# A change to a kernel

A Trainium2 kernel in raw Bass. Each change is traced through the code before it is run; then its result is given, and at the end why.

## The inputs

From the reference program:

~~~python
D_MODEL = 1024
BATCH = 1
SEQ = 512
DEPTH = 1
CHUNK = 64
MIX_WIDTH = D_MODEL
HG_WIDTH = MIX_WIDTH // 2
CONV_WIDTH = MIX_WIDTH - HG_WIDTH
HG_EXPAND = 128
HG_HEADS = HG_WIDTH // HG_EXPAND
HG_DK = HG_EXPAND
HG_DV = HG_WIDTH // HG_HEADS
CONV_K = 3
N_MEM = 256
XA_HEADS = 4
XA_HEAD_DIM = D_MODEL // XA_HEADS
D_FF = ((8 * D_MODEL // 3 + 255) // 256) * 256
IN_COLS = 4 * HG_WIDTH + 3 * CONV_WIDTH
EPS = 1e-6
kernel_name = "hymba_hgrn2_shortconv_macaron_block"
_drawn_inputs = setup_inputs
def setup_inputs(seed: int = 0) -> dict:
    key = jax.random.key(seed)
    ks = iter(jax.random.split(key, 32))
    def nrm(shape, scale):
        return jax.random.normal(next(ks), shape, jnp.float32) * scale
    def gain(shape):
        return 1.0 + nrm(shape, 0.02)
    L = DEPTH
    return {
        "x": nrm((BATCH, SEQ, D_MODEL), 1.0),
        "mem": nrm((BATCH, N_MEM, D_MODEL), 1.0),
        "ffn1_norm": gain((L, D_MODEL)),
        "ffn1_w_gu": nrm((L, D_MODEL, 2 * D_FF), D_MODEL ** -0.5),
        "ffn1_w_down": nrm((L, D_FF, D_MODEL), D_FF ** -0.5),
        "mix_norm": gain((L, D_MODEL)),
        "w_in": nrm((L, D_MODEL, IN_COLS), D_MODEL ** -0.5),
        "lb_logits": nrm((DEPTH + 1, HG_WIDTH), 0.5),
        "hg_norm": gain((L, HG_DV)),
        "conv_w": nrm((L, CONV_K, CONV_WIDTH), CONV_K ** -0.5),
        "conv_norm": gain((L, CONV_WIDTH)),
        "w_out": nrm((L, MIX_WIDTH, D_MODEL), MIX_WIDTH ** -0.5),
        "xa_norm": gain((L, D_MODEL)),
        "mem_norm": gain((L, D_MODEL)),
        "xa_wq": nrm((L, D_MODEL, D_MODEL), D_MODEL ** -0.5),
        "xa_wkv": nrm((L, D_MODEL, 2 * D_MODEL), D_MODEL ** -0.5),
        "xa_wo": nrm((L, D_MODEL, D_MODEL), D_MODEL ** -0.5),
        "ffn2_norm": gain((L, D_MODEL)),
        "ffn2_w_gu": nrm((L, D_MODEL, 2 * D_FF), D_MODEL ** -0.5),
        "ffn2_w_down": nrm((L, D_FF, D_MODEL), D_FF ** -0.5),
        "final_norm": gain((D_MODEL,)),
    }
def setup_inputs(seed=0):
    import zlib
    import numpy as np
    out = dict(_drawn_inputs(seed))
    spreads = {}
    factors = {'ffn1_norm': 5.079,
     'lb_logits': 3.118,
     'hg_norm': 8.0,
     'conv_norm': 4.782,
     'xa_norm': 8.0,
     'mem_norm': 8.0,
     'ffn2_norm': 8.0,
     'final_norm': 2.952}
    for name, (base, spread) in spreads.items():
        noise = np.random.default_rng([zlib.crc32(name.encode()), seed]).standard_normal(out[name].shape)
        drawn = base * np.exp(spread * noise) if base else spread * noise
        out[name] = __import__('jax').numpy.asarray(drawn.astype(out[name].dtype))
    for name, factor in factors.items():
        out[name] = (out[name] * factor).astype(out[name].dtype)
    return out
~~~

## The kernel

This version passes the check below. Parts that the changes do not touch are left out, as marked.

~~~python
import concourse.bass as bass
from concourse import mybir
from contextlib import ExitStack
D = 1024
T = 512
KC = D // 128
FF = 2816
FC = FF // 128
HEADS = 4
CC = 4
M = 256
XH = 4
CHUNK = 64
NCH = T // CHUNK
TT = T // 128
EPS = 1e-6
HALVES = [slice(0, T // 2), slice(T // 2, T)]
SLOTS = 4
UNIT = 1024
DOWN_SPLIT = [8, 8, 6]
LEVELS = [32, 16, 8, 4, 2, 1]
NL = len(LEVELS) + 1
MASK_COLS = 64 * len(LEVELS) + 128
U_FFN1 = 0
N_UP = 2 * FC
N_DOWN = KC * len(DOWN_SPLIT)
U_DOWN1 = U_FFN1 + N_UP
U_MIX = U_DOWN1 + N_DOWN
MIX_SLOTS = [("f", 0), ("q", 0), ("v", 0), ("v", 1), ("v", 2), ("v", 3),
# ... lines 30 to 32 left out
U_WOUT = U_MIX + len(MIX_SLOTS)
U_KT = U_WOUT + KC
XA_ORDER = [("q", 0), ("q", 1), ("vx", 0), ("S", 0), ("vx", 1), ("q", 2), ("T", 0), ("q", 3), ("O", 0),
            ("q", 4), ("S", 1), ("q", 5), ("q", 6), ("T", 1), ("S", 2), ("q", 7), ("O", 1), ("T", 2), ("S", 3), ("O", 2)]
XA_OWN = XA_ORDER.index(("T", 2))
XU = {}
# ... lines 39 to 43 left out
U_WO = _u
U_FFN2 = U_WO + KC
U_DOWN2 = U_FFN2 + N_UP
NU = U_DOWN2 + N_DOWN
PRE = 6
ST = 14
OLD = 4
P_UNIT = 2 * (PRE + ST)
Q = T // 2
NF = PRE + ST
TILES = 26 + NF
PARAMS = {}
# ... lines 56 to 60 left out
NPAR = _at
HEAD_START = [1, 7, 12, 17]
HEAD_STEPS = [("A", 0), ("L", 0), ("L", 1), ("L", 2), ("K", 0), ("Q", 0), ("S", 0), ("O", 0), ("N", 0)]
STEPS = [[(kind, h, a) for h in range(HEADS) for r, (kind, a) in enumerate(HEAD_STEPS)
# ... lines 65 to 67 left out
def block_kernel(nc, w_all, x_t, mem_t, params, consts_mask, ident_d, out):
# ... lines 69 to 71 left out
    ALU = mybir.AluOpType
    ACT = mybir.ActivationFunctionType
    AX = mybir.AxisListType
    MULT, ADD, SUB = ALU.mult, ALU.add, ALU.subtract
    ctx = ExitStack()
    with ctx:
        def sb(name, shape, dt=f32, where=ctx):
            return where.enter_context(nc.sbuf_tensor(name, shape, dt))
        def sem(name):
            return ctx.enter_context(nc.semaphore(name))
        raw = sb("raw", [128, SLOTS, UNIT])
        wh = sb("wh", [128, SLOTS, UNIT], f32r)
        wl = sb("wl", [128, SLOTS, UNIT], f32r)
        x = sb("x", [128, KC, T])
        xh = sb("xh", [128, KC, T], f32r)
        xl = sb("xl", [128, KC, T], f32r)
        rstd = sb("rstd", [128, T])
        acc = sb("acc", [128, T])
        sq = sb("sq", [128, 2, T])
        gbuf = sb("gbuf", [128, 2, T])
        ubuf = sb("ubuf", [128, 2, T])
        convV, lf = ubuf[:, 0, :], ubuf[:, 1, :]
        half_tanh = gbuf[:, 0, :]
        ones = sb("ones", [128, 128])
        ident = sb("ident", [128, 128])
        masks = sb("masks", [128, MASK_COLS], u8)
        par = sb("par", [128, NPAR])
        lbs = sb("lbs", [128, 8, HEADS])
        few = sb("few", [128, 2])
        eps, one = few[:, 0:1], few[:, 1:2]
        cols = sb("cols", [128, TT])
        ffn_mem = ExitStack()
        zf = sb("zf", [128, TILES * T], f32, ffn_mem)
        ffn_mem.close()
        zr = sb("zr", [128, TILES * T], f32r, ffn_mem)
        ffn_mem.close()
        def tiles(z, first, n=1):
            return z[:, first * T:(first + n) * T]
        def by_k(ap):
            return ap.rearrange("p (k t) -> p k t", k=4)
# ... lines 112 to 117 left out
        HID = 26
        xn = tiles(zf, HID + NF - KC, KC).rearrange("p (k t) -> p k t", k=KC)
        def hid(j):
            if j < NF:
                return tiles(zr, j), tiles(zr, HID + j)
            return tiles(zr, NF + 2 * (j - NF)), tiles(zr, NF + 2 * (j - NF) + 1)
        cat_h = sb("cat_h", [128, KC, T], f32r)
        cat_l = sb("cat_l", [128, KC, T], f32r)
        mix_mem = ExitStack()
# ... lines 127 to 129 left out
        V = sb("V", [128, TT, 512], f32, mix_mem)
        b = sb("b", [128, T], f32, mix_mem)
        restart = sb("restart", [128, T], f32, mix_mem)
        X = sb("X", [128, 2, T], f32, mix_mem)
        attn = sb("attn", [128, TT, 128], f32, mix_mem)
        eb = sb("eb", [128, T], f32, mix_mem)
        kd = sb("kd", [128, T], f32, mix_mem)
        kdT = sb("kdT", [128, TT, 128], f32, mix_mem)
        S = sb("S", [128, NCH - 1, 128], f32, mix_mem)
        osq = sb("osq", [128, T], f32, mix_mem)
        onrm = sb("onrm", [128, T], f32, mix_mem)[:, :]
        convC = sb("convC", [128, T], f32, mix_mem)
        convU = sb("convU", [128, 2 + T], f32, mix_mem)
        convO = sb("convO", [128, CC, T], f32, mix_mem)
        mix_mem.close()
        xa_mem = ExitStack()
        kv_mem = ExitStack()
        memf = sb("memf", [128, KC, M], f32, kv_mem)
        mh = sb("mh", [128, KC, M], f32r, kv_mem)
        ml = sb("ml", [128, KC, M], f32r, kv_mem)
# ... lines 150 to 162 left out
        P = ubuf[:, :, :].rearrange("p a t -> p (a t)").rearrange("p (t m) -> p t m", m=M)
        xa_mem.close()
        bank = [ctx.enter_context(nc.psum_tensor(f"bank{i}", [128, 512], f32)) for i in range(4)]
        score_bank = [ctx.enter_context(nc.psum_tensor(f"score{i}", [128, 512], f32)) for i in range(2)]
        o_bank = ctx.enter_context(nc.psum_tensor("o_bank", [128, 512], f32))
        n_bank = ctx.enter_context(nc.psum_tensor("n_bank", [128, 512], f32))
# ... lines 169 to 197 left out
        sq_added = sem("sq_added")
        acc_clear = sem("acc_clear")
        n_done = sem("n_done")
# ... lines 201 to 206 left out
        consts_ready = sem("consts_ready")
# ... lines 208 to 226 left out
        osq_ready = sem("osq_ready")
        cat_new = sem("cat_new")
        cat_hi = sem("cat_hi")
        cat_lo = sem("cat_lo")
# ... lines 231 to 236 left out
        q_hi = sem("q_hi")
        q_lo = sem("q_lo")
        xs_done = sem("xs_done")
        xmax_ready = sem("xmax_ready")
        p_exp = sem("p_exp")
        up_added = [sem(f"up_added{i}") for i in range(2)]
        a22_loaded = [sem(f"a22_loaded{i}") for i in range(2)]
        x_old = sem("x_old")
        xn_new = sem("xn_new")
        xn_hi = sem("xn_hi")
        xn_lo = sem("xn_lo")
        t_new = sem("t_new")
        t_hi = sem("t_hi")
        t_lo = sem("t_lo")
        r1_done = sem("r1_done")
        r3_done = sem("r3_done")
        r4_done = sem("r4_done")
        r5_done = sem("r5_done")
        r6_done = sem("r6_done")
# ... lines 256 to 271 left out
        def pcol(name, i):
            return par[:, PARAMS[name] + i:PARAMS[name] + i + 1]
        DIFFS = len(LEVELS) + 1
        EXPS = DIFFS + 1
        FN = {s_: i for i, s_ in enumerate([s_ for s_ in MIX_SLOTS if s_[0] in "qfg"])}
        SN = {s_: i for i, s_ in enumerate([s_ for s_ in MIX_SLOTS if s_[0] in "qg"])}
        G_UP1 = 0
        G_DOWN1 = G_UP1 + N_UP
        G_MIX = G_DOWN1 + KC
# ... lines 281 to 290 left out
        G_V = SLOT_GROUP[MIX_SLOTS.index(("v", 0))]
        G_WOUT = g
        G_KT = G_WOUT + KC
# ... lines 294 to 298 left out
        G_WO = g
        G_UP2 = G_WO + KC
        G_DOWN2 = G_UP2 + N_UP
        X_GROUP = [None, G_DOWN1, G_WOUT, G_WO, G_DOWN2]
        Q_X0, Q_X1, Q_CONV, Q_X2, Q_X3, Q_X4 = 0, 8, 16, 20, 28, 36
        n_uses = ["ffn1", "mix", "mixcol"]
        for steps_ in STEPS:
            n_uses += [(kind, h) for kind, h, _ in steps_ if kind in ("Q", "S", "N")]
        n_uses += ["conv", "mem", "xa"]
        n_uses += [(kind, i) for kind, i in XA_ORDER + [("T", 3), ("O", 3)] if kind in ("T", "O")]
        n_uses += ["ffn2", "final"]
        N = {n: i for i, n in enumerate(n_uses)}
        roots = [n for n in n_uses if isinstance(n, str) or n[0] == "N"]
        R = {n: i for i, n in enumerate(roots)}
        def score_no(h, a):
            return NL * h + a
        block = ctx.enter_context(nc.Block())
        @block.sync
        def _(sp):
            for k in range(KC):
                sp.dma_start(x[:, k, :], x_t[k, :, :]).then_inc(x_loaded[k], 16)
                if k == 0:
# ... lines 321 to 328 left out
            def whole(first, last):
                with sp.Fori(first // SLOTS, last // SLOTS) as i:
                    for c in range(SLOTS):
                        sp.wait_ge(lo_ready, i * SLOTS + (c - SLOTS + 1))
                        sp.dma_start(raw[:, c, :], w_all[bass.ds(i * SLOTS + c, 1), :, :].rearrange("a p n -> p (a n)"))\
                          .then_inc(raw_loaded[c], 16)
# ... lines 335 to 363 left out
            def lo(slot):
                for k in range(0, KC, 2):
                    two = slice(128 * k, 128 * k + 256)
                    ins = nc.gpsimd.tensor_tensor(wl[:, slot, two], raw[:, slot, two], wh[:, slot, two].bitcast(f32), SUB)
                ins.then_inc(lo_ready, 1)
            def whole(first, last):
                with pool.Fori(first // SLOTS, last // SLOTS) as i:
                    for c in range(SLOTS):
                        pool.wait_ge(hi_ready, i * SLOTS + (c + 1))
                        lo(c)
            def add_up(u0, which, j):
                p = j % 2
                u = u0 + 2 * (PRE + j) + 1
                pool.wait_ge(raw_loaded[u % SLOTS], u // SLOTS * 16)
                pool.dma_start(raw[:, 2 * p + 1, :], w_all[u, :, :], accum_op=ADD).then_inc(up_added[p], 16)
            def pairs(u0, which):
                for j in range(ST):
                    add_up(u0, which, j)
                pool.wait_ge(lo_ready, u0 + P_UNIT)
# ... lines 383 to 387 left out
        def _(act):
            def hi(u):
                slot = u % SLOTS
                act.wait_ge(raw_loaded[slot], u // SLOTS * 16)
                act.wait_ge(unit_used, u + 1 - SLOTS)
                nc.scalar.activation(wh[:, slot, :], raw[:, slot, :], ACT.Copy).then_inc(hi_ready, 1)
            def ahead(u):
                if u + SLOTS < NU:
                    hi(u + SLOTS)
            def ahead_loop(first, i4, c):
                u = first + c + SLOTS
                slot = u % SLOTS
                act.wait_ge(raw_loaded[slot], i4 * (16 // SLOTS) + 16 * (u // SLOTS))
                act.wait_ge(unit_used, i4 + (u + 1 - SLOTS))
                nc.scalar.activation(wh[:, slot, :], raw[:, slot, :], ACT.Copy).then_inc(hi_ready, 1)
            def square(src, n):
                if n >= 2:
                    act.wait_ge(sq_added, n - 1)
                nc.scalar.activation(sq[:, n % 2, :], src, ACT.Square).then_inc(sq_ready, 1)
            def new_x(phase, m, qn, split=True, i=None):
                xs = x[:, m, :] if i is None else x[:, bass.ds(i * 4 + m, 1), :].rearrange("p a t -> p (a t)")
                if i is None:
                    act.wait_ge(group_read, X_GROUP[phase] + m + 5)
                if split:
# ... lines 412 to 414 left out
                    else:
                        dst = xh[:, bass.ds(i * 4 + m, 1), :].rearrange("p a t -> p (a t)")
                        gcol = par[:, bass.ds(i * 4 + (gain[name] + m), 1)]
                    nc.scalar.activation(dst, xs, ACT.Copy, scale=gcol).then_inc(x_hi, 1)
                if i is None and qn + m >= 2:
                    act.wait_ge(sq_added, qn + m - 1)
                nc.scalar.activation(sq[:, (qn + m) % 2, :], xs, ACT.Square).then_inc(sq_ready, 1)
            own = [0]
            def link(ins):
                own[0] += 1
                ins.then_inc(act_step, 1)
                act.wait_ge(act_step, own[0])
            def inverse_root(name, dst, src, width):
                if name not in ("ffn1", "mixcol"):
                    act.preload_act_table_set("natural_log_exp_and_others")
                act.wait_ge(n_done, N[name] + 1)
                link(nc.scalar.activation(dst, src, ACT.Ln, bias=eps, scale=1.0 / width))
                nc.scalar.activation(dst, dst, ACT.Exp, scale=-0.5).then_inc(rms_ready, 1)
            def ffn(norm, which):
                u0, g0, hb = (U_FFN1, G_UP1, 0) if which == 0 else (U_FFN2, G_UP2, FC)
                n0 = ST * which
                def silu(j):
                    act.wait_ge(group_read, g0 + 2 * j + 5)
                    nc.scalar.activation(gbuf[:, j % 2, :], gbuf[:, j % 2, :], ACT.Silu).then_inc(silu_ready, 1)
                def silu_new(j):
                    act.wait_ge(unit_used, u0 + 2 * j + 1)
                    if j < OLD + 2:
                        act.wait_ge(hid_new, OLD * which + j - 1)
                    nc.scalar.activation(gbuf[:, j % 2, :], bank[(g0 + 2 * j) % 4][:, :], ACT.Silu).then_inc(silu_ready, 1)
                def x_split(i):
                    act.wait_ge(xn_new, KC * which + 2 * i + 2)
                    if i < 3:
                        act.wait_ge(x_old, (KC - 1) * which + 2 * i + 2)
                    else:
                        act.wait_ge(unit_used, u0 + 2 * OLD)
                    nc.scalar.activation(xh[:, 2 * i:2 * i + 2, :], xn[:, 2 * i:2 * i + 2, :], ACT.Copy).then_inc(xn_hi, 1)
                def t_split(o):
                    act.wait_ge(t_new, 4 * which + o + 1)
                    nc.scalar.activation(t_h[o], t_f[o], ACT.Copy).then_inc(t_hi, 1)
                def a22_split(p, at, used):
                    act.wait_ge(a22_loaded[p], at)
                    act.wait_ge(unit_used, used)
                    nc.scalar.activation(a22_h[p], a22[p], ACT.Copy).then_inc(a22_hi, 1)
                def g2_split(u, at, used):
                    slot = u % SLOTS
                    act.wait_ge(up_added[slot // 2], at)
                    act.wait_ge(unit_used, used)
                    nc.scalar.activation(wh[:, slot, :], raw[:, slot, :], ACT.Copy).then_inc(hi_ready, 1)
# ... lines 463 to 491 left out
                def hid_split(n):
                    if n == NF // 2 - 1:
                        act.wait_ge(group_read, g0 + P_UNIT + 4)
                    nc.scalar.activation(tiles(zr, 2 * n, 2), tiles(zf, HID + 2 * n, 2), ACT.Copy).then_inc(hid_hi, 2)
                def hid_last(j):
                    act.wait_ge(group_read, g0 + 2 * j + 2 + 4)
                    nc.scalar.activation(hid(j)[0], ubuf[:, j % 2, :], ACT.Copy).then_inc(hid_hi, 1)
# ... lines 499 to 586 left out
            square(x[:, KC - 1, :], Q_X0 + KC - 1)
            act.wait_ge(consts_ready, 3)
            act.wait_ge(lb_diff, 1)
            nc.scalar.activation(lbs[:, 1:3, :], lbs[:, 1:3, :], ACT.Exp).then_inc(lb_exp, 1)
            ffn("ffn1", 0)
            def decays(h, a):
                for l in (2 * a, 2 * a + 1):
                    act.wait_ge(diff_ready, DIFFS * h + l + 1)
                    nc.scalar.activation(X[:, l % 2, :], X[:, l % 2, :], ACT.Exp).then_inc(exp_ready, 1)
            def step(kind, h, a):
# ... lines 597 to 605 left out
                if kind == "L" and (h, a) != (0, 0):
                    decays(h, a)
                if kind == "K":
                    act.wait_ge(diff_ready, DIFFS * (h + 1))
                    nc.scalar.activation(kd[:, :], kd[:, :], ACT.Exp).then_inc(exp_ready, 1)
                    nc.scalar.activation(eb[:, :], b[:, :], ACT.Exp).then_inc(exp_ready, 1)
                if kind == "O":
                    act.wait_ge(o_done, h + 1)
                    nc.scalar.activation(osq[:, :], o_bank[:, :], ACT.Square).then_inc(osq_ready, 1)
                if kind == "N":
                    inverse_root(("N", h), osq[:, :], n_bank[:, :], 128)
                    act.wait_ge(cat_new, h + 1)
                    nc.scalar.activation(cat_h[:, h, :], onrm, ACT.Copy).then_inc(cat_hi, 1)
            for at, (kind, c) in enumerate(MIX_SLOTS):
                if at == 0:
                    inverse_root("mix", rstd[:, :], n_bank[:, :], D)
                if at == 1:
                    inverse_root("mixcol", cols[:, :], n_bank[:, 0:TT], D)
                if kind in "qfg":
# ... lines 625 to 634 left out
                if at == len(MIX_SLOTS) - 2:
                    act.wait_ge(cat_lo, HEADS)
                    act.dma_start(memf[:, :, :], mem_t).then_inc(mem_loaded, 16)
                if kind == "B":
# ... lines 639 to 641 left out
            for c in range(CC):
                act.wait_ge(cat_new, HEADS + c + 1)
                nc.scalar.activation(cat_h[:, HEADS + c, :], convO[:, c, :], ACT.Copy).then_inc(cat_hi, 1)
            act.wait_ge(mem_loaded, 16)
            for k in range(KC):
                if k >= 2:
                    act.wait_ge(msq_added, k)
                nc.scalar.activation(msq[:, k % 2, :], memf[:, k, :], ACT.Square).then_inc(msq_ready, 1)
            for m in range(KC):
                ahead(U_WOUT + m)
                if m == 1:
                    inverse_root("mem", rstd[:, 0:M], n_bank[:, 0:M], D)
                new_x(2, m, Q_X2)
                for k in range(2 * (m - 2), 2 * (m - 1)) if 2 <= m < 6 else ():
                    act.wait_ge(mem_norm, k + 1)
                    nc.scalar.activation(mh[:, k, :], memf[:, k, :], ACT.Copy).then_inc(mem_hi, 1)
            for g in range(KC):
                ahead(U_KT + g)
                if g == 3:
                    inverse_root("xa", rstd[:, :], n_bank[:, :], D)
                act.wait_ge(unit_used, U_KT + g + 1)
                nc.scalar.activation(kTh[:, g, :], bank[(G_KT + g) % 4][:, 0:M], ACT.Copy).then_inc(kv_hi, 1)
            for kind, i in XA_ORDER + [("T", 3), ("O", 3)]:
                if kind == "q":
                    act.wait_ge(group_read, XG["q", i] + 5)
                    nc.scalar.activation(qhl[:, (i // 2) % 2, 0, i % 2, :], gbuf[:, i % 2, :], ACT.Copy)\
                        .then_inc(q_hi, 1)
                    ahead(XU["q", i])
                if kind == "vx":
# ... lines 671 to 673 left out
                    for t in range(2):
                        nc.scalar.activation(vxh[:, t, 512 * i:512 * i + 512], bank[(XG["vx", i] + t) % 4][:, :],
                                             ACT.Copy).then_inc(kv_hi, 1)
                if kind == "S":
                    act.wait_ge(xmax_ready, i + 1)
                    if i > 0:
                        act.wait_ge(n_done, N["T", i - 1] + 1)
                    for t in range(TT):
                        nc.scalar.activation(P[:, t, :], score_bank[t // 2][:, (t % 2) * M:(t % 2 + 1) * M], ACT.Exp,
# ... lines 683 to 688 left out
                if kind == "O":
                    act.wait_ge(n_done, N["O", i] + 1)
                    for d, bk in enumerate((o_bank, n_bank)):
                        nc.scalar.activation(cat_h[:, 2 * i + d, :], bk[:, :], ACT.Copy).then_inc(cat_hi, 1)
            for m in range(KC):
                ahead(U_WO + m)
                new_x(3, m, Q_X3)
            ffn("ffn2", 1)
            act.preload_act_table_set("natural_log_exp_and_others")
            act.wait_ge(sq_added, Q_X4 + KC - 2)
            for h, bk in enumerate((n_bank, o_bank)):
                act.wait_ge(x_half, h + 1)
                nc.scalar.activation(sq[:, 1, HALVES[h]], x[:, KC - 1, HALVES[h]], ACT.Square).then_inc(sq_half, 1)
                act.wait_ge(n_done, N["final"] + h + 1)
                link(nc.scalar.activation(rstd[:, HALVES[h]], bk[:, HALVES[h]], ACT.Ln, bias=eps, scale=1.0 / D))
                nc.scalar.activation(rstd[:, HALVES[h]], rstd[:, HALVES[h]], ACT.Exp, scale=-0.5).then_inc(rms_ready, 1)
        @block.vector
        def _(dve):
            steps = [0]
            def link(ins):
                steps[0] += 1
                ins.then_inc(dve_step, 1)
                dve.wait_ge(dve_step, steps[0])
                return ins
            V_ = nc.vector
            V_.memset(ones[:, :], 1.0).then_inc(consts_ready, 1)
            V_.memset(one, 1.0).then_inc(consts_ready, 1)
            V_.memset(eps, EPS).then_inc(consts_ready, 1)
            link(V_.memset(acc[:, :], 0.0))
            V_.memset(rstd[:, :], 0.0).then_inc(group_read, 4)
            V_.memset(cols[:, :], 0.0).then_inc(c21_read, 2)
            dve.wait_ge(piece_loaded[0], 16)
            V_.tensor_copy(wh[:, :, 0:128], raw[:, :, 0:128]).then_inc(first_hi, 1)
            dve.wait_ge(par_loaded, 16)
            l0 = par[:, PARAMS["lb"]:PARAMS["lb"] + HEADS]
            l1 = par[:, PARAMS["lb"] + HEADS:PARAMS["lb"] + 2 * HEADS]
            link(V_.tensor_tensor(lbs[:, 0, :], l0, l1, ALU.max))
            V_.tensor_tensor(lbs[:, 1, :], l0, lbs[:, 0, :], SUB)
            V_.tensor_tensor(lbs[:, 2, :], l1, lbs[:, 0, :], SUB).then_inc(lb_diff, 1)
            def chunk_lo(phase, m, qn, i=None, split=True):
                off = 0 if i is None else i * 4
                if split:
# ... lines 731 to 736 left out
                    dve.wait_ge(x_hi, off + (KC * phase + m + 1))
                    V_.scalar_tensor_tensor(out=dl, in0=xs, scalar=gcol, in1=dh.bitcast(f32), op0=MULT, op1=SUB)\
                        .then_inc(x_lo, 1)
                add_squares(qn + m, off)
            def add_squares(n, off=0):
                dve.wait_ge(sq_ready, off + (n + 1))
                if n > 0:
                    dve.wait_ge(sq_added, off + n)
                V_.tensor_tensor(acc[:, :], acc[:, :], sq[:, n % 2, :], ADD).then_inc(sq_added, 1)
            def norm_of(name):
                dve.wait_ge(rms_ready, R[name] + 1)
                if name not in ("ffn1", "ffn2", "mix"):
                    clear()
            cleared = [0]
            def clear():
                cleared[0] += 1
                V_.memset(acc[:, :], 0.0).then_inc(acc_clear, 1)
                dve.wait_ge(acc_clear, cleared[0])
            def update_x(m, g, u, scale, i=None, nd=1):
                off = 0 if i is None else i * 4
                xs = x[:, m, :] if i is None else x[:, bass.ds(i * 4 + m, 1), :].rearrange("p a t -> p (a t)")
                dve.wait_ge(unit_used, (0 if i is None else i * (4 * nd)) + (u + nd * (m + 1)))
                V_.scalar_tensor_tensor(out=xs, in0=bank[(g + m) % 4][:, :], scalar=scale, in1=xs,
                                        op0=MULT, op1=ADD).then_inc(group_read, 1)
# ... lines 761 to 763 left out
                def gate(j):
                    dve.wait_ge(unit_used, u0 + 2 * j + 1)
                    V_.tensor_tensor(gbuf[:, j % 2, :], bank[(g0 + 2 * j) % 4][:, :], rstd[:, :], MULT)\
                        .then_inc(group_read, 1)
                def up(j):
                    dve.wait_ge(unit_used, u0 + 2 * j + 2)
                    V_.scalar_tensor_tensor(out=ubuf[:, j % 2, :], in0=bank[(g0 + 2 * j + 1) % 4][:, :], scalar=-1.0,
                                            in1=rstd[:, :], op0=MULT, op1=MULT).then_inc(group_read, 1)
                def hid_old(j):
                    dve.wait_ge(group_read, g0 + 2 * j + 2 + 4)
                    dve.wait_ge(silu_ready, hb + j + 1)
                    V_.tensor_tensor(tiles(zf, HID + j), ubuf[:, j % 2, :], gbuf[:, j % 2, :], MULT).then_inc(hid_new, 1)
                def hid_direct(j, dst):
                    dve.wait_ge(unit_used, u0 + 2 * j + 2)
                    dve.wait_ge(silu_ready, hb + j + 1)
                    V_.scalar_tensor_tensor(out=dst, in0=bank[(g0 + 2 * j + 1) % 4][:, :], scalar=-1.0,
                                            in1=gbuf[:, j % 2, :], op0=MULT, op1=MULT).then_inc(group_read, 2)
                def x_norm(k):
                    V_.scalar_tensor_tensor(out=xn[:, k, :], in0=x[:, k, :], scalar=pcol(norm, k), in1=rstd[:, :],
                                            op0=MULT, op1=MULT).then_inc(xn_new, 1)
                def x_low(i):
                    dve.wait_ge(xn_hi, 4 * which + i + 1)
                    two = slice(2 * i, 2 * i + 2)
                    V_.tensor_tensor(xl[:, two, :], xn[:, two, :], xh[:, two, :].bitcast(f32), SUB).then_inc(xn_lo, 2)
# ... lines 788 to 801 left out
                def t_low(o):
                    dve.wait_ge(t_hi, 4 * which + o + 1)
                    V_.tensor_tensor(t_l[o], t_f[o], t_h[o].bitcast(f32), SUB).then_inc(t_lo, 1)
                def unit_low(u, off=None):
                    slot = u % SLOTS
                    dve.wait_ge(hi_ready, u + 1 if off is None else off + (u + 1))
                    V_.tensor_tensor(wl[:, slot, :], raw[:, slot, :], wh[:, slot, :].bitcast(f32), SUB).then_inc(lo_ready, 1)
                def sums_make(p, n, refill=True):
                    if refill:
                        dve.wait_ge(sums_lo, n)
                    V_.tensor_tensor(sums[:, 0:T], raw[:, 2 * p + 1, T:2 * T], raw[:, 2 * p, 0:T], ADD).then_inc(s2_made, 1)
                    dve.wait_ge(s2_made, n + 1)
                    V_.tensor_tensor(sums[:, T:2 * T], sums[:, 0:T], raw[:, 2 * p, T:2 * T], ADD).then_inc(sums_made, 1)
                def a22_low(p, n):
                    dve.wait_ge(a22_hi, n + 1)
                    V_.tensor_tensor(a22_l[p], a22[p], a22_h[p].bitcast(f32), SUB).then_inc(a22_lo, 1)
                def sums_low(n):
                    dve.wait_ge(sums_hi, n + 1)
                    V_.tensor_tensor(sum_l, sums, sum_h.bitcast(f32), SUB).then_inc(sums_lo, 1)
                def hid_part(j, i, half):
                    at = (HID + PRE + j) * T + Q * half
                    return zf[:, at:at + Q] if i is None else zf[:, bass.ds(i * (2 * T) + at, Q)]
                def c22(j, n, u):
                    p = j % 2
                    dve.wait_ge(unit_used, u + (u0 + 2 * (PRE + j) + 2))
                    dve.wait_ge(p5_kept, n + 1)
                    V_.tensor_tensor(ubuf[:, p, Q:T], E_bank[p], p5, ADD).then_inc(c22_read, 1)
                def hid22(j, i, n):
                    p = j % 2
                    dve.wait_ge(c22_read, n + 1)
                    dve.wait_ge(silu_ready, n + (hb - n0 + PRE + 1))
                    V_.tensor_tensor(hid_part(j, i, 1), ubuf[:, p, Q:T], gbuf[:, p, Q:T], MULT)
                def hid21(j, i, n):
                    p = j % 2
                    dve.wait_ge(r4_done, n + 1)
                    ins = V_.tensor_tensor(hid_part(j, i, 0), E_bank[p], gbuf[:, p, 0:Q], MULT)
                    if j < ST - 1:
                        ins.then_inc(c21_read, 1)
                    else:
                        ins.then_inc(group_read, 2)
                def c11(j, n, u):
                    p = j % 2
                    dve.wait_ge(unit_used, u + (u0 + 2 * (PRE + j) + 1))
                    dve.wait_ge(p1_kept, n + 1)
                    ins = V_.tensor_tensor(gbuf[:, p, 0:Q], b_bank[p], p1[p], ADD)
                    if j == ST - 1:
                        ins.then_inc(group_read, 2 * ST - 2)
                def c12(j, n):
                    p = j % 2
                    dve.wait_ge(r3_done, n + 1)
                    dve.wait_ge(v2_kept, n + 1)
                    V_.tensor_tensor(gbuf[:, p, Q:T], c_bank[p], v2, ADD).then_inc(gate_made, 1)
# ... lines 854 to 922 left out
                def hid_low(n):
                    dve.wait_ge(hid_hi, hb + 2 * n + 2)
                    V_.tensor_tensor(tiles(zr, HID + 2 * n, 2), tiles(zf, HID + 2 * n, 2),
                                     tiles(zr, 2 * n, 2).bitcast(f32), SUB).then_inc(hid_lo, 2)
                def hid_last(j):
                    dve.wait_ge(hid_hi, hb + j + 1)
                    V_.tensor_tensor(hid(j)[1], ubuf[:, j % 2, :], hid(j)[0].bitcast(f32), SUB).then_inc(hid_lo, 1)
# ... lines 930 to 980 left out
            def blocks(t_, m):
                return t_.rearrange("p (n s m) -> p n s m", s=2, m=m)
            def differences(h, a):
                m = LEVELS[a]
                nb = T // (2 * m)
                if h or a >= 2:
                    dve.wait_ge(score_done, score_no(h, a - 2) + 1 if a >= 2 else score_no(h - 1, a + 4) + 1)
                bb, xx = blocks(b[:, :], m), blocks(X[:, a % 2, :], m)
                mid = bb[:, :, 0, m - 1:m].to_broadcast([128, nb, m])
                V_.tensor_tensor(xx[:, :, 1, :], bb[:, :, 1, :], mid, SUB)
                V_.tensor_tensor(xx[:, :, 0, :], mid, bb[:, :, 0, :], SUB).then_inc(diff_ready, 1)
            def factors(h, a):
                m = LEVELS[a]
                xx, qq, kk = (blocks(t_, m) for t_ in (X[:, a % 2, :], qb[:, h % 2, :], fb[:, h % 2, :]))
                dve.wait_ge(exp_ready, EXPS * h + a + 1)
                V_.tensor_tensor(xx[:, :, 1, :], xx[:, :, 1, :], qq[:, :, 1, :], MULT)
                V_.tensor_tensor(xx[:, :, 0, :], xx[:, :, 0, :], kk[:, :, 0, :], MULT).then_inc(score_in, 1)
# ... lines 998 to 1015 left out
            def step(kind, h, a):
# ... lines 1017 to 1043 left out
                if kind == "Q":
                    take_scores(h, 6)
                    dve.wait_ge(exp_ready, EXPS * (h + 1))
                    V_.tensor_tensor(qb[:, h % 2, :], qb[:, h % 2, :], eb[:, :], MULT).then_inc(qd_ready, 1)
                    dve.wait_ge(n_done, N["Q", h] + 1)
                    V_.tensor_copy(kdT[:, :, :], n_bank[:, :].rearrange("p (t k) -> p t k", t=TT))\
                        .then_inc(kdT_ready, 1)
                if kind == "S":
                    dve.wait_ge(n_done, N["S", h] + 1)
                    for c in range(NCH - 1):
                        u = (n_bank, o_bank)[c % 2][:, 128 * (c // 2):128 * (c // 2 + 1)]
                        if c == 0:
                            ins = V_.tensor_copy(S[:, 0, :], u)
                        else:
                            ins = V_.scalar_tensor_tensor(out=S[:, c, :], in0=S[:, c - 1, :],
                                                          scalar=eb[:, CHUNK * (c + 1) - 1:CHUNK * (c + 1)],
                                                          in1=u, op0=MULT, op1=ADD)
                        ins.then_inc(S_ready, 1)
                        dve.wait_ge(S_ready, (NCH - 1) * h + c + 1)
                if kind == "N":
                    dve.wait_ge(rms_ready, R["N", h] + 1)
                    V_.tensor_tensor(onrm, o_bank[:, :], osq[:, :], MULT).then_inc(o_read, 1)
                    dve.wait_ge(o_read, h + 1)
                    dve.wait_ge(silu_done, SN["g", h] + 1)
                    V_.scalar_tensor_tensor(out=onrm, in0=onrm, scalar=pcol("hgn", 0),
                                            in1=gb[:, h % 2, :], op0=MULT, op1=MULT).then_inc(cat_new, 1)
                    dve.wait_ge(cat_hi, h + 1)
                    V_.tensor_tensor(cat_l[:, h, :], onrm, cat_h[:, h, :].bitcast(f32), SUB)\
                        .then_inc(cat_lo, 1)
            for at, (kind, c) in enumerate(MIX_SLOTS):
                g = SLOT_GROUP[at]
# ... lines 1075 to 1122 left out
            for c in range(CC + 1):
                if c < CC:
                    V_.scalar_tensor_tensor(out=convO[:, c, :], in0=convO[:, c, :], scalar=pcol("convn", c),
                                            in1=osq[:, :], op0=MULT, op1=MULT).then_inc(cat_new, 1)
                if c > 0:
                    dve.wait_ge(cat_hi, HEADS + c)
                    V_.tensor_tensor(cat_l[:, HEADS + c - 1, :], convO[:, c - 1, :],
                                     cat_h[:, HEADS + c - 1, :].bitcast(f32), SUB).then_inc(cat_lo, 1)
            clear()
            V_.memset(rstd[:, M:2 * M], 0.0).then_inc(msq_added, 1)
# ... lines 1133 to 1136 left out
            for m in range(KC):
                update_x(m, G_WOUT, U_WOUT, 1.0)
                if m == 2:
                    dve.wait_ge(rms_ready, R["mem"] + 1)
                for k in range(2 * (m - 2), 2 * (m - 1)) if 2 <= m < 6 else ():
                    V_.scalar_tensor_tensor(out=memf[:, k, :], in0=memf[:, k, :], scalar=pcol("mem", k),
                                            in1=rstd[:, 0:M], op0=MULT, op1=MULT).then_inc(mem_norm, 1)
                chunk_lo(2, m, Q_X2)
                for k in range(2 * (m - 2), 2 * (m - 1)) if 2 <= m < 6 else ():
                    dve.wait_ge(mem_hi, k + 1)
                    V_.tensor_tensor(ml[:, k, :], memf[:, k, :], mh[:, k, :].bitcast(f32), SUB).then_inc(mem_lo, 1)
            for g in range(KC):
                dve.wait_ge(kv_hi, g + 1)
                V_.tensor_tensor(kTl[:, g, :], bank[(G_KT + g) % 4][:, 0:M], kTh[:, g, :].bitcast(f32), SUB)\
                    .then_inc(group_read, 1)
            norm_of("xa")
            for kind, i in XA_ORDER + [("T", 3), ("O", 3)]:
                if kind == "q":
                    g = XG["q", i]
                    dve.wait_ge(unit_used, XU["q", i] + 1)
                    V_.tensor_tensor(gbuf[:, i % 2, :], bank[g % 4][:, :], rstd[:, :], MULT).then_inc(group_read, 1)
                    dve.wait_ge(q_hi, i + 1)
                    slot = (i // 2) % 2
                    V_.tensor_tensor(qhl[:, slot, 1, i % 2, :], gbuf[:, i % 2, :], qhl[:, slot, 0, i % 2, :].bitcast(f32),
                                     SUB).then_inc(q_lo, 1)
                if kind == "vx":
                    for t in range(2):
                        cs = slice(512 * i, 512 * i + 512)
                        dve.wait_ge(kv_hi, KC + 2 * i + t + 1)
                        V_.tensor_tensor(vxl[:, t, cs], bank[(XG["vx", i] + t) % 4][:, :],
                                         vxh[:, t, cs].bitcast(f32), SUB).then_inc(group_read, 1)
                if kind == "S":
                    dve.wait_ge(xs_done, i + 1)
# ... lines 1170 to 1213 left out
        def _(pe):
            def product(out_, a, b_, first, last):
                nc.tensor.matmul(out_, a[0], b_[0], start=first, stop=False)
                nc.tensor.matmul(out_, a[0], b_[1], start=False, stop=False)
                return nc.tensor.matmul(out_, a[1], b_[0], start=False, stop=last)
            def wpair(slot, lo, hi_):
                return wh[:, slot, lo:hi_], wl[:, slot, lo:hi_]
            def group(u, g, x_phase=None, src=(xh, xl), cols_=T, ready=None, release=None):
# ... lines 1222 to 1233 left out
                last.then_inc(unit_used, 1)
            def n_wait(name):
                if N[name] == 0:
                    return
                prev = n_uses[N[name] - 1]
                if prev[0] == "Q":
                    pe.wait_ge(kdT_ready, prev[1] + 1)
                elif prev[0] == "S":
                    pe.wait_ge(S_ready, (NCH - 1) * (prev[1] + 1))
                elif prev[0] == "T":
                    pe.wait_ge(pt_lo, 2 * prev[1] + 2)
                elif prev[0] == "O":
                    pe.wait_ge(cat_lo, KC + 2 * prev[1] + 2)
                else:
                    pe.wait_ge(rms_ready, R[prev] + 1)
            def sum_squares(name, added):
                pe.wait_ge(sq_added, added)
                n_wait(name)
                nc.tensor.matmul(n_bank[:, :], ones[:, :], acc[:, :], start=True, stop=True)\
                    .then_inc(n_done, 1)
            def ffn(which, norm, qn):
                u0, g0, hb = (U_FFN1, G_UP1, 0) if which == 0 else (U_FFN2, G_UP2, FC)
                ph = 0 if which == 0 else 3
                if which == 0:
                    pe.wait_ge(group_read, SLOTS)
                    for k in range(KC - 2):
# ... lines 1260 to 1302 left out
                def seven(out_, a, at, b_, cols_, first):
                    for k in range(4):
                        ks = slice(at + 128 * k, at + 128 * k + 128)
                        bh, bl = b_[0][:, k, cols_], b_[1][:, k, cols_]
                        nc.tensor.matmul(out_, a[0][:, ks], bh, start=first and k == 0, stop=False, skip_group_check=True)
                        nc.tensor.matmul(out_, a[0][:, ks], bl, start=False, stop=False, skip_group_check=True)
                        last = nc.tensor.matmul(out_, a[1][:, ks], bh, start=False, stop=k == 3, skip_group_check=True)
                    return last
                lower, upper = (xh[:, 0:4, :], xl[:, 0:4, :]), (xh[:, 4:8, :], xl[:, 4:8, :])
                left, right, every = slice(0, Q), slice(Q, T), slice(0, Q)
                def tt(o):
                    return t_h[o], t_l[o]
                def first_product(j, n, u):
                    p = j % 2
                    pe.wait_ge(lo_ready, u + (u0 + 2 * (PRE + j) + 1))
                    pe.wait_ge(c21_read, n + (1 - which))
                    if p == 1:
                        pe.wait_ge(group_read, g0 + 2 * PRE + 4)
                    seven(E_bank[p], (wh[:, 2 * p, :], wl[:, 2 * p, :]), 0, lower, left, True).then_inc(r1_done, 1)
# ... lines 1322 to 1394 left out
            def final_sum(h):
                if h == 0:
                    pe.wait_ge(sq_added, Q_X4 + KC - 1)
                    n_wait("final")
                bk = (n_bank, o_bank)[h][:, HALVES[h]]
                nc.tensor.matmul(bk, ones[:, :], acc[:, HALVES[h]], start=True, stop=False)
                pe.wait_ge(sq_half, h + 1)
                nc.tensor.matmul(bk, ones[:, :], sq[:, 1, HALVES[h]], start=False, stop=True).then_inc(n_done, 1)
# ... lines 1403 to 1406 left out
            def step(kind, h, a):
# ... lines 1408 to 1435 left out
                if kind == "S":
                    pe.wait_ge(kdT_ready, h + 1)
                    pe.wait_ge(group_read, G_V + TT + 4)
                    n_wait(("S", h))
                    if h > 0:
                        pe.wait_ge(o_read, h)
                    for half, bk in enumerate((n_bank, o_bank)):
                        for c in range(half, NCH - 1, 2):
                            rows = slice(64 * half, 64 * half + 64)
                            last = nc.tensor.matmul(bk[:, 128 * (c // 2):128 * (c // 2 + 1)],
                                                    kdT[rows, c // 2, :], V[rows, c // 2, 128 * h:128 * h + 128],
                                                    start=True, stop=True)
                    last.then_inc(n_done, 1)
                if kind == "O":
                    pe.wait_ge(S_ready, (NCH - 1) * (h + 1))
# ... lines 1451 to 1453 left out
                        nc.tensor.matmul(o_bank[:, ts], V[:, t, 128 * h:128 * h + 128], attn[:, t, :],
                                         start=(t == 0), stop=False, skip_group_check=True)
                    pe.wait_ge(qd_ready, h + 1)
                    for c in range(1, NCH):
                        cs = slice(CHUNK * c, CHUNK * c + CHUNK)
                        last = nc.tensor.matmul(o_bank[:, cs], S[:, c - 1, :], qb[:, h % 2, cs],
                                                start=False, stop=(c == NCH - 1), skip_group_check=True)
                    last.then_inc(o_done, 1)
                if kind == "N":
                    pe.wait_ge(osq_ready, h + 1)
                    n_wait(("N", h))
                    nc.tensor.matmul(n_bank[:, :], ones[:, :], osq[:, :], start=True, stop=True).then_inc(n_done, 1)
            for at, (kind, c) in enumerate(MIX_SLOTS):
                u = U_MIX + at
                if kind == "v":
                    pe.wait_ge(lo_ready, u + 1)
                    for t in range(TT):
                        g = G_V + t
                        if c == 0:
                            pe.wait_ge(group_read, g + 1)
                        for kk in range(2):
# ... lines 1475 to 1483 left out
                if at == 1:
                    n_wait("mixcol")
                    for t in range(TT):
                        last = nc.tensor.matmul(n_bank[:, t:t + 1], acc[:, 128 * t:128 * t + 128], ones[:, 0:1],
                                                start=True, stop=True)
                    last.then_inc(n_done, 1)
                for st in STEPS[at]:
                    step(*st)
            def together(u0, g0, at_k, ready):
                def part(c, k):
                    return product(bank[(g0 + c) % 4][:, :], wpair((u0 + c) % SLOTS, 128 * k, 128 * k + 128),
                                   (cat_h[:, k, :], cat_l[:, k, :]), k == 0, k == KC - 1)
# ... lines 1496 to 1509 left out
            def out_part(c, ks):
                for k in ks:
                    if c == 0:
                        pe.wait_ge(cat_lo, k + 1)
                    if k == 0:
                        pe.wait_ge(lo_ready, U_WOUT + c + 1)
                        pe.wait_ge(group_read, G_WOUT + c + 1)
                    last = product(bank[(G_WOUT + c) % 4][:, :], wpair((U_WOUT + c) % SLOTS, 128 * k, 128 * k + 128),
                                   (cat_h[:, k, :], cat_l[:, k, :]), k == 0, k == KC - 1)
                if k == KC - 1:
                    last.then_inc(unit_used, 1)
# ... lines 1521 to 1588 left out
            def xa_steps(*steps):
                return lambda: [xa_step(kind, i) for kind, i in steps]
            together(U_WO, G_WO, {0: xa_steps(("T", 2), ("S", 3)), 1: xa_steps(("O", 2)),
                                  2: xa_steps(("T", 3)), 3: xa_steps(("O", 3))}, KC)
# ... lines 1593 to 1599 left out
    def k_major(mat):
        return mat.reshape(-1, 128, mat.shape[1]).transpose(1, 0, 2).reshape(128, -1)
    def cols128(mat, c):
        return k_major(mat[:, 128 * c:128 * c + 128])
# ... lines 1604 to 1631 left out
def _level_masks():
    import numpy as np
    s, t = np.arange(128)[:, None], np.arange(128)[None, :]
    masks = [(s // (2 * m) == t // (2 * m)) & (s % (2 * m) < m) & (t % (2 * m) >= m) for m in LEVELS]
    masks = [mask[:, np.arange(128) % (2 * m) >= m] for mask, m in zip(masks, LEVELS)]
    return np.concatenate(masks + [s == t], 1).astype(np.float32)
def kernel(**inputs):
# ... lines 1639 to 1644 left out
    def column(v):
        return v.reshape(-1, 128).T
# ... lines 1647 to 1653 left out
    args = [nc.dram_tensor(n, a.shape, mybir.dt.from_np(a.dtype), kind="ExternalInput").ap() for n, a in arrays.items()]
    out = nc.dram_tensor("out_t", (KC, 128, T), mybir.dt.float32, kind="ExternalOutput").ap()
# ... lines 1656 to 1660 left out
~~~

## The check

Each version is built for the chip and then run in the instruction-level simulator with its race detector on. The run must end, and the outputs must be finite and agree with the reference within bounds. A version can fail by a data race, a semaphore race, a deadlock, NaN or inf, wrong values, a read of memory that it has not written, or a refusal by the build. The simulator fills memory that was never written with NaN and refuses most reads of bytes that still belong to an earlier tile. The race detector takes semaphore waits and drains, with what follows from them, as order. Queue order serves between TensorE's matmuls and transposes, except in the row-tile case below; on another engine it does not order a compute instruction's write after an earlier compute instruction's read, whatever the distance. It also counts as data races, when nothing orders them, two engines on one PSUM bank and 32-partition quadrant, reads included; two matmuls from different row tiles of one tiling mode into one bank and quadrant; and two Pool instructions in which different Q7 cores both read or both write the same 16 partitions, the cores being counted from each operand's start partition. A wait on an engine's compute instruction covers its earlier compute instructions. Most reads of SBUF or PSUM bytes last written under another tensor's name are refused, padding included.

## Change 1, to the kernel above

~~~diff
--- before.py
+++ after.py
@@ -87,12 +87,16 @@
         xl = sb("xl", [128, KC, T], f32r)
         rstd = sb("rstd", [128, T])
         acc = sb("acc", [128, T])
-        sq = sb("sq", [128, 2, T])
+        sq_mem = ExitStack()
+        sq = sb("sq", [128, 2, T], f32, sq_mem)
+        sq_mem.close()
+        sqr = sb("sqr", [128, 2, T], f32r)
         gbuf = sb("gbuf", [128, 2, T])
         ubuf = sb("ubuf", [128, 2, T])
         convV, lf = ubuf[:, 0, :], ubuf[:, 1, :]
         half_tanh = gbuf[:, 0, :]
         ones = sb("ones", [128, 128])
+        ones_r = sb("ones_r", [128, 128], f32r)
         ident = sb("ident", [128, 128])
         masks = sb("masks", [128, MASK_COLS], u8)
         par = sb("par", [128, NPAR])
@@ -136,8 +140,12 @@
         kd = sb("kd", [128, T], f32, mix_mem)
         kdT = sb("kdT", [128, TT, 128], f32, mix_mem)
         S = sb("S", [128, NCH - 1, 128], f32, mix_mem)
-        osq = sb("osq", [128, T], f32, mix_mem)
-        onrm = sb("onrm", [128, T], f32, mix_mem)[:, :]
+        o_mem = ExitStack()
+        osq = sb("osq", [128, T], f32, o_mem)
+        onrm = sb("onrm", [128, T], f32, o_mem)[:, :]
+        o_mem.close()
+        osq_l = sb("osq_l", [128, T], f32r, mix_mem)
+        osq_h = sb("osq_h", [128, T], f32r, mix_mem)
         convC = sb("convC", [128, T], f32, mix_mem)
         convU = sb("convU", [128, 2 + T], f32, mix_mem)
         convO = sb("convO", [128, CC, T], f32, mix_mem)
@@ -243,6 +251,11 @@
         a22_loaded = [sem(f"a22_loaded{i}") for i in range(2)]
         x_old = sem("x_old")
         xn_new = sem("xn_new")
+        acc_hi = sem("acc_hi")
+        acc_lo = sem("acc_lo")
+        osq_hi = sem("osq_hi")
+        osq_lo = sem("osq_lo")
+        ones_ready = sem("ones_ready")
         xn_hi = sem("xn_hi")
         xn_lo = sem("xn_lo")
         t_new = sem("t_new")
@@ -308,6 +321,7 @@
         n_uses += [(kind, i) for kind, i in XA_ORDER + [("T", 3), ("O", 3)] if kind in ("T", "O")]
         n_uses += ["ffn2", "final"]
         N = {n: i for i, n in enumerate(n_uses)}
+        SPLIT = {"mix": 0, "xa": 1, "ffn2": 2}
         roots = [n for n in n_uses if isinstance(n, str) or n[0] == "N"]
         R = {n: i for i, n in enumerate(roots)}
         def score_no(h, a):
@@ -425,6 +439,9 @@
                 ins.then_inc(act_step, 1)
                 act.wait_ge(act_step, own[0])
             def inverse_root(name, dst, src, width):
+                if name in SPLIT:
+                    act.wait_ge(sq_added, {"mix": Q_X1, "xa": Q_X2, "ffn2": Q_X3}[name] + KC)
+                    nc.scalar.activation(sqr[:, 0, :], acc[:, :], ACT.Copy).then_inc(acc_hi, 1)
                 if name not in ("ffn1", "mixcol"):
                     act.preload_act_table_set("natural_log_exp_and_others")
                 act.wait_ge(n_done, N[name] + 1)
@@ -612,6 +629,10 @@
                 if kind == "O":
                     act.wait_ge(o_done, h + 1)
                     nc.scalar.activation(osq[:, :], o_bank[:, :], ACT.Square).then_inc(osq_ready, 1)
+                    act.wait_ge(osq_ready, h + 1)
+                    if h > 0:
+                        act.wait_ge(cat_lo, h)
+                    nc.scalar.activation(osq_h[:, :], osq[:, :], ACT.Copy).then_inc(osq_hi, 1)
                 if kind == "N":
                     inverse_root(("N", h), osq[:, :], n_bank[:, :], 128)
                     act.wait_ge(cat_new, h + 1)
@@ -713,6 +734,8 @@
             V_ = nc.vector
             V_.memset(ones[:, :], 1.0).then_inc(consts_ready, 1)
             V_.memset(one, 1.0).then_inc(consts_ready, 1)
+            dve.wait_ge(consts_ready, 1)
+            V_.tensor_copy(ones_r[:, :], ones[:, :]).then_inc(ones_ready, 1)
             V_.memset(eps, EPS).then_inc(consts_ready, 1)
             link(V_.memset(acc[:, :], 0.0))
             V_.memset(rstd[:, :], 0.0).then_inc(group_read, 4)
@@ -744,6 +767,9 @@
                     dve.wait_ge(sq_added, off + n)
                 V_.tensor_tensor(acc[:, :], acc[:, :], sq[:, n % 2, :], ADD).then_inc(sq_added, 1)
             def norm_of(name):
+                if name in SPLIT:
+                    dve.wait_ge(acc_hi, SPLIT[name] + 1)
+                    V_.tensor_tensor(sqr[:, 1, :], acc[:, :], sqr[:, 0, :].bitcast(f32), SUB).then_inc(acc_lo, 1)
                 dve.wait_ge(rms_ready, R[name] + 1)
                 if name not in ("ffn1", "ffn2", "mix"):
                     clear()
@@ -1061,6 +1087,8 @@
                         ins.then_inc(S_ready, 1)
                         dve.wait_ge(S_ready, (NCH - 1) * h + c + 1)
                 if kind == "N":
+                    dve.wait_ge(osq_hi, h + 1)
+                    V_.tensor_tensor(osq_l[:, :], osq[:, :], osq_h[:, :].bitcast(f32), SUB).then_inc(osq_lo, 1)
                     dve.wait_ge(rms_ready, R["N", h] + 1)
                     V_.tensor_tensor(onrm, o_bank[:, :], osq[:, :], MULT).then_inc(o_read, 1)
                     dve.wait_ge(o_read, h + 1)
@@ -1247,6 +1275,13 @@
                 else:
                     pe.wait_ge(rms_ready, R[prev] + 1)
             def sum_squares(name, added):
+                if name in SPLIT:
+                    pe.wait_ge(acc_lo, SPLIT[name] + 1)
+                    n_wait(name)
+                    pe.wait_ge(ones_ready, 1)
+                    nc.tensor.matmul(n_bank[:, :], ones_r[:, :], sqr[:, 0, :], start=True, stop=False)
+                    nc.tensor.matmul(n_bank[:, :], ones_r[:, :], sqr[:, 1, :], start=False, stop=True).then_inc(n_done, 1)
+                    return
                 pe.wait_ge(sq_added, added)
                 n_wait(name)
                 nc.tensor.matmul(n_bank[:, :], ones[:, :], acc[:, :], start=True, stop=True)\
@@ -1460,9 +1495,11 @@
                                                 start=False, stop=(c == NCH - 1), skip_group_check=True)
                     last.then_inc(o_done, 1)
                 if kind == "N":
-                    pe.wait_ge(osq_ready, h + 1)
+                    pe.wait_ge(osq_lo, h + 1)
                     n_wait(("N", h))
-                    nc.tensor.matmul(n_bank[:, :], ones[:, :], osq[:, :], start=True, stop=True).then_inc(n_done, 1)
+                    pe.wait_ge(ones_ready, 1)
+                    nc.tensor.matmul(n_bank[:, :], ones_r[:, :], osq_h[:, :], start=True, stop=False)
+                    nc.tensor.matmul(n_bank[:, :], ones_r[:, :], osq_l[:, :], start=False, stop=True).then_inc(n_done, 1)
             for at, (kind, c) in enumerate(MIX_SLOTS):
                 u = U_MIX + at
                 if kind == "v":
~~~

### Trace

1. The diff, hunk by hunk.
 - `sq` goes into `sq_mem`, closed at once, and `sqr` [128,2,512] f32r takes its place; `ones_r` [128,128] f32r is new.
 - `osq` and `onrm` go into `o_mem`, closed at once; `osq_l` and `osq_h` (f32r) follow at those addresses.
 - New semaphores: `acc_hi`, `acc_lo`, `osq_hi`, `osq_lo`, `ones_ready`. `SPLIT` = mix 0, xa 1, ffn2 2.
 - ScalarE `inverse_root`: for SPLIT names, waits on `sq_added` and copies `acc` to `sqr[:, 0, :]`.
 - ScalarE step "O": copies `osq` to `osq_h`.
 - VectorE start: copies `ones` to `ones_r`.
 - VectorE `norm_of`: for SPLIT names, writes `sqr[:, 1, :]` and raises `acc_lo`. Step "N": writes `osq_l` and raises `osq_lo`.
 - TensorE `sum_squares` and step "N": two f32r matmuls into `n_bank`, after `acc_lo` or `osq_lo`.

2. Start of VectorE. `dve.wait_ge(consts_ready, 1)` stands after two memsets that each raise it. Can the second memset meet it alone? The Trainium skill's PSUM page gives VectorE a strict FIFO queue, so the `ones` memset comes first, and a wait on the later one would cover it. `ones_r` is written under its own name and TensorE waits `ones_ready` 1. This closes.

3. `sq` against `sqr`. For mix the ScalarE wait is `Q_X1 + KC` = 8 + 8 = 16; for xa, 20 + 8 = 28; for ffn2, 28 + 8 = 36. Each is the count after the eighth addition of that phase, so both halves of `sq` have been read and `acc` is final. The VectorE write to `sqr[:, 1, :]` waits `acc_hi`, which carries that order. Both halves are written under the name `sqr` before the matmuls read them. ScalarE's later `sq` writes follow its wait on `n_done`, after both matmuls. The memory side holds.

4. `clear()` against the new reads of `acc`. In `norm_of("xa")` it follows `rms_ready`, which follows ScalarE's copy and, through `acc_lo` and `n_done`, VectorE's subtraction. No race there.

5. `osq_l` over `osq`. `V_.tensor_tensor(osq_l[:, :], osq[:, :], osq_h...)` works in place, element for element. Then `inverse_root(("N", h), osq[:, :], ...)` rewrites `osq` under its own name after `n_done`, and VectorE reads `osq` after `rms_ready`. No read under a stale name appears.

6. `osq_h` over `onrm`. For h = 0 nothing earlier reads those bytes. For h = 1 and h = 3 ScalarE waits `cat_lo` h, raised after VectorE's last read of `onrm` and, through `cat_hi`, after ScalarE's own read. VectorE's write of `onrm` in "N" follows `rms_ready`, hence the matmul on `osq_h`. The bytes are ordered.

7. Operands and space. Both f32r matmul operands have f32r names written by engines, 128 × 512 fits one bank, and the first matmul of each pair has start=True. The only growth is `ones_r`, 512 bytes per partition, since the other new buffers reuse freed addresses; no total is formed.

8. Waits for mix. TensorE now needs `acc_lo` 1, which VectorE gives only in `norm_of("mix")`, after ScalarE's copy at slot 0. The VectorE call of `norm_of("mix")` lies in left-out lines, so its position is not judged.

9. Waits for xa. Does VectorE reach `norm_of("xa")` before anything that needs its result? On ScalarE the loop is `for g in range(KC)`: at g = 0, 1 and 2 it copies `kTh[:, g, :]` and raises `kv_hi` to 1, 2 and 3. At g = 3, `inverse_root("xa", ...)` comes before the g = 3 copy. It raises `acc_hi`, then stops at `act.wait_ge(n_done, N[name] + 1)`.

10. That `n_done` count comes from TensorE's `sum_squares("xa", ...)`, which now first does `pe.wait_ge(acc_lo, SPLIT[name] + 1)`, that is `acc_lo` 2. The only increment of `acc_lo` is in `norm_of`: mix gives at most 1, and the second is the xa call. Wherever TensorE's left-out call stands, it cannot pass earlier.

11. On VectorE the printed lines are `for g in range(KC): dve.wait_ge(kv_hi, g + 1)` with the `kTl` subtraction, and only then `norm_of("xa")`. At g = 0, 1, 2 the waits 1, 2, 3 pass. At g = 3 it needs `kv_hi` 4. The printed increments beyond 3 are ScalarE's g = 3..7 copies and the later "vx" copies, all behind the blocked `inverse_root`.

12. The ring is therefore closed: ScalarE waits `n_done`, TensorE waits `acc_lo` 2, VectorE waits `kv_hi` 4, ScalarE owes `kv_hi` 4. Before the change TensorE waited only on `sq_added` 28, all of whose additions come from `chunk_lo` in the earlier VectorE loop, so VectorE's late arrival at `norm_of` did no harm.

13. Could another source break the ring? `n_done` counts rise in TensorE's order through `n_uses`, and "xa" precedes every ("T", i), so no later matmul supplies the count. The ring holds on every schedule.

14. ffn2 comes later and is not reached. The head step "N" has VectorE give `osq_lo` before its own `rms_ready` wait, needing only ScalarE's earlier "O" copy; the surrounding left-out step lines are not judged.

15. Weighing: the memory reuse of steps 3 to 6 is ordered, and no printed line shows an earlier certain fault. The xa ring is met on every schedule, midway through the K groups of the cross-attention. The forecast is that the run stops there with ScalarE, TensorE and VectorE each waiting on the next.

Verdict before the run: it deadlocks (chance of passing: 3 in 100).

### Result

The version deadlocked.

~~~text
DeadlockException: Deadlock detected!
simulate(): machine quiescent with 19 timeline(s) still parked — deadlock:
  core 0 I-1341: parked on SemWait { wait: SyncWait { sync_type: semaphore, id: 142, ant_name: Some("n_done"), wait_mode: sem_ge_imm, wait_value: Some(18), wait_reg: None }, receive_overhead_ns: 8 }
  core 0 I-2994: parked on SemWait { wait: SyncWait { sync_type: semaphore, id: 178, ant_name: Some("kv_hi"), wait_mode: sem_ge_imm, wait_value: Some(4), wait_reg: None }, receive_overhead_ns: 7 }
  core 0 I-410: parked on SemWait { wait: SyncWait { sync_type: semaphore, id: 133, ant_name: Some("hi_ready"), wait_mode: sem_ge_reg, wait_value: None, wait_reg: Some("Pool_tmp_407") }, receive_overhead_ns: 35 }
[cut]
~~~

## Trying a fix

Steps 9 to 12 found this fault: the parked `n_done` 18 is ScalarE's wait for "xa" (index 17), and `kv_hi` 4 is VectorE's wait at g = 3. The cut message's `hi_ready` line is Pool's. Both split halves must precede the K loops.

~~~diff
--- before.py
+++ after.py
@@ -439,8 +439,10 @@
                 ins.then_inc(act_step, 1)
                 act.wait_ge(act_step, own[0])
+            def acc_split(name):
+                act.wait_ge(sq_added, {"mix": Q_X1, "xa": Q_X2, "ffn2": Q_X3}[name] + KC)
+                nc.scalar.activation(sqr[:, 0, :], acc[:, :], ACT.Copy).then_inc(acc_hi, 1)
             def inverse_root(name, dst, src, width):
-                if name in SPLIT:
-                    act.wait_ge(sq_added, {"mix": Q_X1, "xa": Q_X2, "ffn2": Q_X3}[name] + KC)
-                    nc.scalar.activation(sqr[:, 0, :], acc[:, :], ACT.Copy).then_inc(acc_hi, 1)
+                if name == "mix":
+                    acc_split(name)
                 if name not in ("ffn1", "mixcol"):
                     act.preload_act_table_set("natural_log_exp_and_others")
@@ -677,4 +679,5 @@
                     act.wait_ge(mem_norm, k + 1)
                     nc.scalar.activation(mh[:, k, :], memf[:, k, :], ACT.Copy).then_inc(mem_hi, 1)
+            acc_split("xa")
             for g in range(KC):
                 ahead(U_KT + g)
@@ -715,4 +718,5 @@
                 ahead(U_WO + m)
                 new_x(3, m, Q_X3)
+            acc_split("ffn2")
             ffn("ffn2", 1)
             act.preload_act_table_set("natural_log_exp_and_others")
@@ -767,8 +771,10 @@
                     dve.wait_ge(sq_added, off + n)
                 V_.tensor_tensor(acc[:, :], acc[:, :], sq[:, n % 2, :], ADD).then_inc(sq_added, 1)
+            def acc_low(name):
+                dve.wait_ge(acc_hi, SPLIT[name] + 1)
+                V_.tensor_tensor(sqr[:, 1, :], acc[:, :], sqr[:, 0, :].bitcast(f32), SUB).then_inc(acc_lo, 1)
             def norm_of(name):
-                if name in SPLIT:
-                    dve.wait_ge(acc_hi, SPLIT[name] + 1)
-                    V_.tensor_tensor(sqr[:, 1, :], acc[:, :], sqr[:, 0, :].bitcast(f32), SUB).then_inc(acc_lo, 1)
+                if name in ("mix", "ffn2"):
+                    acc_low(name)
                 dve.wait_ge(rms_ready, R[name] + 1)
                 if name not in ("ffn1", "ffn2", "mix"):
@@ -1174,4 +1180,5 @@
                     dve.wait_ge(mem_hi, k + 1)
                     V_.tensor_tensor(ml[:, k, :], memf[:, k, :], mh[:, k, :].bitcast(f32), SUB).then_inc(mem_lo, 1)
+            acc_low("xa")
             for g in range(KC):
                 dve.wait_ge(kv_hi, g + 1)
~~~

After `sq_added` 28, only ScalarE's copy and VectorE's subtraction lie before `acc_lo` 2, and neither waits on a K group, so the ring opens wherever TensorE takes its sum. Each increment still occurs once. The ScalarE copy for ffn2 is also placed before its waits on weight units. The remaining risk is ffn2: VectorE's `norm_of` call and TensorE's sum there are in left-out lines and could still close another ring. Chance of passing: 80 in 100.

The patched version passed the check.

The run confirms that the xa ring is gone; it was not run on a chip. It tests no hunk alone, and the ffn2 move rests on left-out lines. "Both split halves must precede the K loops" is too strong: ScalarE, parked on `n_done` 18, had already raised `acc_hi`, so VectorE's move opens that ring. The cure keeps the split; ScalarE's first three K copies now stand behind the wait for `sq_added`.

## Why change 1 failed

The deciding rule is that a queue stops at a wait that cannot be met, and everything behind that wait stops with it. Before the change TensorE's xa sum needed nothing from `norm_of`, which protected the same loops. A chip would hang too; the Trainium skill's page on debugging hangs names unsatisfiable semaphore waits as a cause.

The trace in hindsight. Steps 9 to 12 decided it. The message shows two of the ring's three waits, `n_done` 18 and `kv_hi` 4; TensorE's wait for `acc_lo` 2 is not among the printed lines.

Step 12 says TensorE "waited only on `sq_added` 28"; the old code ran `pe.wait_ge(sq_added, added)` and then `n_wait(name)`, and the argument at the xa call is not printed. Nor do all 28 additions come from the earlier VectorE loop, as that step has it: `Q_X2` is 20, so that loop makes only the last eight.

Step 6 says "For h = 0 nothing earlier reads those bytes". The freed `zr` spans 46 × 2048 = 94208 bytes, and the printed tensors from `cat_h` on put `onrm` 62976 bytes in, plus left-out ones. Unless those reach 31232, FFN1 tiles lay there. The step also names only h = 1 and h = 3, while `if h > 0` gives h = 2 the same wait.

Step 8 left the mix order open; the first run settles it by reaching the xa wait. The ffn2 path of step 14 is settled by the patched version, in which ScalarE's copy for ffn2 stands earlier.

To carry over. When an instruction gains a wait on a value that another engine makes, check that this engine reaches the making line without first needing, directly or through a third engine, a count that stands behind that instruction or behind a wait for its result.
